# Two-stage decoder: chunked retention, then windowed attention over shared keys

A Trainium2 kernel in Tile, and a series of changes to it. Each change is traced through the code, then its result is given.

`phase_a` walks units of one 512-row group and one of four retention heads: `main` normalises and transposes rows and projects q, k, v and the gate, `ret` runs chunked retention with a carried state `S32`, and `out_a` projects the result, adds it to x1 and, on the last head, stores x1 in the DRAM tiles `xmid`. `phase_b` reads `xmid`, builds shared keys and values per group, and for each of two kv heads runs 128-wide windowed softmax attention with bias and sinks, a gate and an output projection into `out`. Operands of most matmuls are split into a high and a low float32r part, so a product usually takes three matmuls. Projections accumulate in the four `pp` banks, everything else on the matrix engine uses the four `rr` banks, and `drive` interleaves two generators so that their instructions are written alternately. Semaphores are generated from the tile accesses, and each tag's slot count limits how many of its tiles are live.

## The inputs

The reference program's inputs, by name, type and shape:

~~~text
x: float32 [1, 2048, 1024]
a_norm_g: float32 [1, 1024]
a_w_in: float32 [1, 1024, 6144]
a_w_out: float32 [1, 2048, 1024]
kv_norm_g: float32 [1024]
w_kv: float32 [1024, 256]
k_norm_g: float32 [64]
rel_bias: float32 [32, 16]
b_norm_g: float32 [1, 1024]
b_w_in: float32 [1, 1024, 2048]
b_q_norm_g: float32 [1, 64]
b_sinks: float32 [1, 16]
b_w_out: float32 [1, 1024, 1024]
~~~

## The kernel

This version passes the check below.

~~~python
import math
from contextlib import ExitStack
import numpy as np
import concourse.bass as bass
import concourse.tile as tile
from concourse import mybir
from concourse.masks import make_identity
from concourse._compat import with_exitstack
F32 = mybir.dt.float32
F32R = mybir.dt.float32r
BF16 = mybir.dt.bfloat16
AF = mybir.ActivationFunctionType
ALU = mybir.AluOpType
AX = mybir.AxisListType
P = 128
D = 1024
KT = D // P
T = 512
MT = T // P
RH = 4
DK = 256
DV = 512
HD = 64
QH = 16
KVH = 2
GQ = QH // KVH
EPS = 1e-6
RB, WB, PB = 2, 2, 3
NBUCK = 32
WINDOW = 128
def drive(main, side, ratio):
    main_on = side_on = True
    while main_on or side_on:
        for _ in range(ratio):
            if main_on:
                main_on = next(main, "end") != "end"
        if side_on:
            side_on = next(side, "end") != "end"
@with_exitstack
def tile_yoco(ctx, tc, x, w_a, wo_a, w_kv, w_b, wo_b, ag, kvg, bg, kng, qng,
              relb, sinks, cos_t, sin_t, mask_t, vdec, epsd, onehot, out):
    nc = tc.nc
    S = x.shape[0]
    NG = S // T
    gamC = [float((1.0 - 2.0 ** (-5.0 - h)) ** 128) for h in range(RH)]
    dram = ctx.enter_context(tc.tile_pool(name="dram", bufs=1, space=bass.MemoryType.DRAM))
    const = ctx.enter_context(tc.tile_pool(name="const", bufs=1))
    xtp = ctx.enter_context(tc.tile_pool(name="xtp", bufs=1))
    wp = ctx.enter_context(tc.tile_pool(name="wp", bufs=3))
    x1p = ctx.enter_context(tc.tile_pool(name="x1p", bufs=MT))
    small = ctx.enter_context(tc.tile_pool(name="small", bufs=4))
    pp = ctx.enter_context(tc.tile_pool(name="pp", bufs=4, space=bass.MemoryType.PSUM))
    rr = ctx.enter_context(tc.tile_pool(name="rr", bufs=4, space=bass.MemoryType.PSUM))
    xmid = [dram.tile([P, D], F32, name=f"xmid{i}") for i in range(S // P)]
    ident = const.tile([P, P], F32, name="ident")
    make_identity(nc, ident)
    ident_r = const.tile([P, P], F32R, name="ident_r")
    nc.vector.tensor_copy(ident_r, ident)
    neghalf = const.tile([P, GQ], F32, name="neghalf")
    nc.vector.memset(neghalf, -0.5)
    def bank(name):
        return rr.tile([P, 512], F32, tag="rr", name=name)
    def rsqrt_mean(ss, n, width, name, eps=EPS):
        r = small.tile([P, width], F32, tag=f"r{width}", name=f"r_{name}")
        nc.gpsimd.tensor_scalar(r, ss, 1.0 / n, eps, op0=ALU.mult, op1=ALU.add)
        nc.gpsimd.tensor_tensor(r, r, neghalf[:, :width], op=ALU.pow)
        return r
    def wload(src, cols, name, kscale=None):
        kn = 1024 // cols
        raw = wp.tile([P, kn, cols], F32, tag="raw", bufs=RB, name=f"raw_{name}")
        nc.sync.dma_start(raw, src)
        hi = wp.tile([P, kn, cols], F32R, tag="whi", bufs=WB, name=f"whi_{name}")
        lo = wp.tile([P, kn, cols], F32R, tag="wlo", bufs=WB, name=f"wlo_{name}")
        if kscale is None:
            nc.scalar.copy(hi, raw)
            nc.vector.tensor_tensor(lo, raw, hi.bitcast(F32), op=ALU.subtract)
        else:
            for k in range(kn):
                nc.scalar.mul(hi[:, k, :], raw[:, k, :], kscale[:, k : k + 1])
                nc.vector.scalar_tensor_tensor(
                    lo[:, k, :], raw[:, k, :], kscale[:, k : k + 1], hi[:, k, :].bitcast(F32),
                    op0=ALU.mult, op1=ALU.subtract)
        return hi, lo
    def proj(src, nk, xhi, xlo, feat, evac, name, kscale=None, cols=512):
        kn = 1024 // cols
        bk = [pp.tile([P, 512], F32, tag="pp", name=f"pp_{name}_{m}") for m in range(4)]
        for kp in range(nk // kn):
            hi, lo = wload(src[kp], cols, f"{name}_{kp}",
                           None if kscale is None else kscale[:, kp * kn : (kp + 1) * kn])
            for kk in range(kn):
                k = kp * kn + kk
                st, sp = k == 0, k == nk - 1
                for m in range(4):
                    sl = slice(m * P, (m + 1) * P)
                    o = bk[m][:, :cols]
                    if feat:
                        nc.tensor.matmul(o, hi[:, kk, sl], xhi[:, k, :], start=st, stop=False)
                        nc.tensor.matmul(o, hi[:, kk, sl], xlo[:, k, :], start=False, stop=False)
                        nc.tensor.matmul(o, lo[:, kk, sl], xhi[:, k, :], start=False, stop=sp)
                    else:
                        nc.tensor.matmul(o, xhi[:, k, sl], hi[:, kk, :], start=st, stop=False)
                        nc.tensor.matmul(o, xhi[:, k, sl], lo[:, kk, :], start=False, stop=False)
                        nc.tensor.matmul(o, xlo[:, k, sl], hi[:, kk, :], start=False, stop=sp)
            yield
        for m in range(4):
            evac(m, bk[m])
        yield
    def prep(rows, g, gb, name):
        xhi = xtp.tile([P, KT, T], F32R, tag="xhi", name=f"xhi_{name}")
        xlo = xtp.tile([P, KT, T], F32R, tag="xlo", name=f"xlo_{name}")
        for m in range(MT):
            xin = wp.tile([P, D], F32, tag="raw", bufs=RB, name=f"xin_{name}_{m}")
            nc.sync.dma_start(xin, rows(m))
            junk = small.tile([P, D], BF16, tag="junk", bufs=1, name=f"jx_{name}_{m}")
            ss = small.tile([P, 1], F32, tag="ss1", name=f"ssx_{name}_{m}")
            nc.scalar.activation(junk, xin, AF.Square, accum_out=ss)
            r = rsqrt_mean(ss, D, 1, f"x_{name}_{m}")
            if gb is None:
                nc.vector.tensor_scalar_mul(xin, xin, r)
            else:
                nc.vector.scalar_tensor_tensor(xin, xin, r, gb, op0=ALU.mult, op1=ALU.mult)
            sl = slice(m * P, (m + 1) * P)
            for half in range(2):
                tp = bank(f"xt_{name}_{m}_{half}")
                for k in range(4):
                    kk = half * 4 + k
                    nc.tensor.transpose(tp[:, k * P : (k + 1) * P],
                                        xin[:, kk * P : (kk + 1) * P], ident)
                t3 = tp.rearrange("p (k t) -> p k t", k=4)
                ks = slice(half * 4, half * 4 + 4)
                nc.scalar.copy(xhi[:, ks, sl], t3)
                nc.vector.tensor_tensor(xlo[:, ks, sl], t3, xhi[:, ks, sl].bitcast(F32),
                                        op=ALU.subtract)
            yield
        return xhi, xlo
    def out_proj(src, ohi, olo, x1, dst, name):
        for half in range(2):
            hs = slice(half * 512, (half + 1) * 512)
            def evac(m, ps):
                nc.vector.tensor_tensor(x1[m][:, hs], x1[m][:, hs], ps, op=ALU.add)
                if dst is not None and half == 1:
                    nc.sync.dma_start(dst(m), x1[m])
            yield from proj(src[half], 4, ohi, olo, False, evac, f"{name}_{half}")
    def load_x1(rows, name):
        x1 = []
        for m in range(MT):
            t = x1p.tile([P, D], F32, tag="x1", name=f"x1_{name}_{m}")
            nc.sync.dma_start(t, rows(m))
            x1.append(t)
        return x1
    def phase_a(pa):
        cst = pa["const"]
        p1, p2, vp, gp = pa["p1"], pa["p2"], pa["v"], pa["g"]
        agb = cst.tile([P, D], F32, name="agb")
        nc.sync.dma_start(agb, ag.partition_broadcast(P))
        mask = cst.tile([P, P], F32, name="mask")
        nc.sync.dma_start(mask, mask_t)
        vd = cst.tile([P, RH], F32, name="vd")
        nc.sync.dma_start(vd, vdec)
        ep = cst.tile([P, RH], F32, name="ep")
        nc.sync.dma_start(ep, epsd)
        S32 = [cst.tile([P, 2, DV], F32, name=f"S{h}") for h in range(RH)]
        units = [(g, h) for g in range(NG) for h in range(RH)]
        nu = len(units)
        st = {}
        def main(u):
            g, h = units[u]
            n = f"a{u}"
            if h == 0:
                xt = yield from prep(lambda m: x[(g * MT + m) * P : (g * MT + m + 1) * P, :],
                                     g, agb, n)
                cs = p1.tile([P, T], F32, tag="cos", name=f"cos_{n}")
                sn = p1.tile([P, T], F32, tag="sin", name=f"sin_{n}")
                nc.sync.dma_start(cs, cos_t[:, g * T : (g + 1) * T])
                nc.sync.dma_start(sn, sin_t[:, g * T : (g + 1) * T])
                st["g"] = (xt, cs, sn)
            (xhi, xlo), cs, sn = st["g"]
            q = p2.tile([P, 2, T], F32, tag="q", name=f"q_{n}")
            k = p2.tile([P, 2, T], F32, tag="k", name=f"k_{n}")
            held = []
            def evac_qk(m, ps):
                held.append(ps)
                if m % 2:
                    dst = (q, k)[m // 2]
                    p_1, p_2 = held[m - 1], held[m]
                    t = [p2.tile([P, T], F32, tag="th", name=f"th_{n}_{m}_{i}") for i in range(2)]
                    nc.vector.tensor_tensor(dst[:, 0, :], p_1, cs, op=ALU.mult)
                    nc.vector.tensor_tensor(t[1], p_1, sn, op=ALU.mult)
                    nc.vector.tensor_tensor(t[0], p_2, sn, op=ALU.mult)
                    nc.vector.tensor_tensor(dst[:, 1, :], p_2, cs, op=ALU.mult)
                    nc.vector.tensor_tensor(dst[:, 0, :], dst[:, 0, :], t[0], op=ALU.subtract)
                    nc.vector.tensor_tensor(dst[:, 1, :], dst[:, 1, :], t[1], op=ALU.add)
            yield from proj(w_a[h, 0], KT, xhi, xlo, True, evac_qk, f"{n}qk")
            vhi, vlo, gate = [], [], []
            def evac_v(m, ps):
                a = vp.tile([P, DV], F32R, tag="vhi", name=f"vhi_{n}_{m}")
                b = vp.tile([P, DV], F32R, tag="vlo", name=f"vlo_{n}_{m}")
                nc.scalar.mul(a, ps, vd[:, h : h + 1])
                nc.vector.scalar_tensor_tensor(b, ps, vd[:, h : h + 1], a.bitcast(F32),
                                               op0=ALU.mult, op1=ALU.subtract)
                vhi.append(a)
                vlo.append(b)
            yield from proj(w_a[h, 1], KT, xhi, xlo, False, evac_v, f"{n}v")
            def evac_g(m, ps):
                a = gp.tile([P, DV], F32, tag="gate", name=f"gate_{n}_{m}")
                nc.scalar.activation(a, ps, AF.Silu)
                gate.append(a)
            yield from proj(w_a[h, 2], KT, xhi, xlo, False, evac_g, f"{n}g")
            st[u] = (q, k, vhi, vlo, gate)
        def ret(u):
            g, h = units[u]
            n = f"r{u}"
            q, k, vhi, vlo, gate = st.pop(u)
            if h == 0:
                st["x1"] = load_x1(lambda m: x[(g * MT + m) * P : (g * MT + m + 1) * P, :], n)
            ohi = p1.tile([P, 4, T], F32R, tag="ohi", name=f"ohi_{n}")
            olo = p1.tile([P, 4, T], F32R, tag="olo", name=f"olo_{n}")
            sp = bank(f"sc_{n}")
            for c in range(MT):
                sl = slice(c * P, (c + 1) * P)
                for d in range(2):
                    nc.tensor.matmul(sp[:, sl], k[:, d, sl], q[:, d, sl], start=d == 0, stop=d == 1)
            s = p1.tile([P, MT, P], F32, tag="s", name=f"s_{n}")
            nc.vector.tensor_tensor(s, sp.rearrange("p (c i) -> p c i", c=MT),
                                    mask.unsqueeze(1).to_broadcast([P, MT, P]), op=ALU.mult)
            shi = p1.tile([P, MT, P], F32R, tag="shi", name=f"shi_{n}")
            slo = p1.tile([P, MT, P], F32R, tag="slo", name=f"slo_{n}")
            nc.scalar.copy(shi, s)
            nc.vector.tensor_tensor(slo, s, shi.bitcast(F32), op=ALU.subtract)
            qhi = p1.tile([P, 2, T], F32R, tag="qhi", name=f"qhi_{n}")
            qlo = p1.tile([P, 2, T], F32R, tag="qlo", name=f"qlo_{n}")
            nc.scalar.copy(qhi, q)
            nc.vector.tensor_tensor(qlo, q, qhi.bitcast(F32), op=ALU.subtract)
            for c in range(MT):
                C = g * MT + c
                first, last = C == 0, C == NG * MT - 1
                sl = slice(c * P, (c + 1) * P)
                if c % 2 == 0 and not (C + 1 == NG * MT - 1 and False):
                    kp = bank(f"kt_{n}_{c}")
                    for cc in range(2):
                        for d in range(2):
                            nc.tensor.transpose(
                                kp[:, cc * DK + d * P : cc * DK + (d + 1) * P],
                                k[:, d, (c + cc) * P : (c + cc + 1) * P], ident)
                    khi = p2.tile([P, 2, DK], F32R, tag="khi", name=f"khi_{n}_{c}")
                    klo = p2.tile([P, 2, DK], F32R, tag="klo", name=f"klo_{n}_{c}")
                    k3 = kp.rearrange("p (c d) -> p c d", c=2)
                    nc.scalar.mul(khi, k3, gamC[h])
                    nc.vector.scalar_tensor_tensor(klo, k3, gamC[h], khi.bitcast(F32),
                                                   op0=ALU.mult, op1=ALU.subtract)
                dl = []
                if not last:
                    for d in range(2):
                        ps = bank(f"dl_{n}_{c}_{d}")
                        ds_ = slice(d * P, (d + 1) * P)
                        kh, kl = khi[:, c % 2, ds_], klo[:, c % 2, ds_]
                        nc.tensor.matmul(ps, kh, vhi[c], start=True, stop=False)
                        nc.tensor.matmul(ps, kh, vlo[c], start=False, stop=False)
                        nc.tensor.matmul(ps, kl, vhi[c], start=False, stop=True)
                        dl.append(ps)
                op = bank(f"o_{n}_{c}")
                if not first:
                    Shi, Slo = st["S", h]
                    for d in range(2):
                        nc.tensor.matmul(op, qhi[:, d, sl], Shi[:, d, :], start=d == 0, stop=False)
                        nc.tensor.matmul(op, qhi[:, d, sl], Slo[:, d, :], start=False, stop=False)
                        nc.tensor.matmul(op, qlo[:, d, sl], Shi[:, d, :], start=False, stop=False)
                nc.tensor.matmul(op, shi[:, c, :], vhi[c], start=first, stop=False)
                nc.tensor.matmul(op, shi[:, c, :], vlo[c], start=False, stop=False)
                nc.tensor.matmul(op, slo[:, c, :], vhi[c], start=False, stop=True)
                if not last:
                    for d in range(2):
                        if first:
                            nc.vector.tensor_copy(S32[h][:, d, :], dl[d])
                        else:
                            nc.vector.scalar_tensor_tensor(S32[h][:, d, :], S32[h][:, d, :],
                                                           gamC[h], dl[d], op0=ALU.mult, op1=ALU.add)
                    if c < MT - 1:
                        split_state(h, f"{n}_{c}")
                junk = small.tile([P, D], BF16, tag="junk", bufs=1, name=f"jo_{n}_{c}")
                ss = small.tile([P, 1], F32, tag="ss1", name=f"sso_{n}_{c}")
                nc.scalar.activation(junk[:, :DV], op, AF.Square, accum_out=ss)
                r = rsqrt_mean(ss, DV, 1, f"o_{n}_{c}", eps=ep[:, h : h + 1])
                og = gate[c]
                nc.vector.scalar_tensor_tensor(og, op, r, og, op0=ALU.mult, op1=ALU.mult)
                tp = bank(f"ot_{n}_{c}")
                for e in range(4):
                    nc.tensor.transpose(tp[:, e * P : (e + 1) * P], og[:, e * P : (e + 1) * P], ident)
                t3 = tp.rearrange("p (k t) -> p k t", k=4)
                nc.scalar.copy(ohi[:, :, sl], t3)
                nc.vector.tensor_tensor(olo[:, :, sl], t3, ohi[:, :, sl].bitcast(F32), op=ALU.subtract)
                yield
            if u + 1 < nu and (units[u + 1][0] > 0):
                split_state(units[u + 1][1], n)
            st["o", u] = (ohi, olo, st["x1"])
        def out_a(u):
            g, h = units[u]
            dst = None
            if h == RH - 1:
                dst = lambda m: xmid[g * MT + m]
            yield from out_proj(wo_a[h], *st.pop(("o", u)), dst, f"ao{u}")
        def split_state(h, n):
            a = p1.tile([P, 2, DV], F32R, tag="Shi", name=f"Shi_{n}")
            b = p1.tile([P, 2, DV], F32R, tag="Slo", name=f"Slo_{n}")
            nc.scalar.copy(a, S32[h])
            nc.vector.tensor_tensor(b, S32[h], a.bitcast(F32), op=ALU.subtract)
            st["S", h] = (a, b)
        for _ in main(0):
            pass
        for u in range(nu):
            drive(main(u + 1) if u + 1 < nu else iter(()), ret(u), 2)
            for _ in out_a(u):
                pass
    def phase_b(pb):
        cst = pb["const"]
        p1, p2 = pb["p1"], pb["p2"]
        kvgs = cst.tile([P, KT], F32, name="kvgs")
        nc.sync.dma_start(kvgs, kvg)
        bgs = cst.tile([P, KT], F32, name="bgs")
        nc.sync.dma_start(bgs, bg)
        gq = cst.tile([P, HD], F32, name="gq")
        gk = cst.tile([P, HD], F32, name="gk")
        nc.sync.dma_start(gq, qng.partition_broadcast(P))
        nc.sync.dma_start(gk, kng.partition_broadcast(P))
        nc.vector.scalar_tensor_tensor(gk, gk, HD ** -0.5, gq, op0=ALU.mult, op1=ALU.mult)
        snk = cst.tile([P, QH], F32, name="snk")
        nc.sync.dma_start(snk, sinks.partition_broadcast(P))
        bias = cst.tile([P, QH, 2 * P], F32, name="bias")
        nc.sync.dma_start(bias, bass.AP(tensor=bdr.tensor, offset=bdr.offset + P - 1,
                                        ap=[[383, P], [P * 384, QH], [1, 2 * P]]))
        units = [(g, kv) for g in range(NG) for kv in range(KVH)]
        nu = len(units)
        st = {}
        def main(u):
            g, kv = units[u]
            n = f"b{u}"
            if kv == 0:
                st["xt"] = yield from prep(lambda m: xmid[g * MT + m], g, None, n)
                xhi, xlo = st["xt"]
                kst = p2.tile([P, KVH * 2, MT, P], F32R, tag="kst", name=f"kst_{n}")
                vst = p2.tile([P, MT, KVH * HD], F32, tag="vst", name=f"vst_{n}")
                st["kv", g] = (kst, vst)
                def evac_kv(m, ps):
                    sq = p1.tile([P, 512], F32, tag="qn", name=f"sqk_{n}_{m}")
                    nc.scalar.activation(sq[:, : KVH * HD], ps[:, : KVH * HD], AF.Square)
                    ss = small.tile([P, GQ], F32, tag="ss8", name=f"ssk_{n}_{m}")
                    nc.vector.tensor_reduce(ss[:, :KVH], sq[:, : KVH * HD].rearrange("p (h d) -> p h d", d=HD),
                                            axis=AX.X, op=ALU.add)
                    r = rsqrt_mean(ss[:, :KVH], HD, KVH, f"k_{n}_{m}")
                    kn = p1.tile([P, 512], F32, tag="qn", name=f"kn_{n}_{m}")[
                        :, : KVH * HD].rearrange("p (h d) -> p h d", d=HD)
                    for v_ in range(KVH):
                        nc.vector.scalar_tensor_tensor(kn[:, v_, :], ps[:, v_ * HD : (v_ + 1) * HD],
                                                       r[:, v_ : v_ + 1], gk, op0=ALU.mult, op1=ALU.mult)
                    nc.scalar.copy(vst[:, m, :], ps[:, KVH * HD : 2 * KVH * HD])
                    kd = p1.tile([P, GQ, 2 * HD], F32R, tag="qs", name=f"kd_{n}_{m}")[:, : 2 * KVH, :].rearrange(
                        "p (a b) d -> p a b d", b=2)
                    nc.scalar.copy(kd[:, :, 0, 0:HD], kn)
                    nc.vector.tensor_tensor(kd[:, :, 1, 0:HD], kn, kd[:, :, 0, 0:HD].bitcast(F32),
                                            op=ALU.subtract)
                    nc.vector.tensor_copy(kd[:, :, :, HD : 2 * HD], kd[:, :, :, 0:HD].bitcast(F32))
                    tp = bank(f"ktp_{n}_{m}")
                    tr = tp.bitcast(F32R)
                    for j in range(4):
                        nc.tensor.transpose(tr[:, j * P : (j + 1) * P], kd[:, j // 2, j % 2, :], ident_r)
                    nc.vector.tensor_copy(kst[:, :, m, :], tp.rearrange("p (a t) -> p a t", a=4))
                yield from proj(w_kv, KT, xhi, xlo, False, evac_kv, f"{n}kv", kscale=kvgs, cols=256)
            xhi, xlo = st["xt"]
            qst = []
            def evac_q(m, ps):
                sq = p1.tile([P, 512], F32, tag="qn", name=f"sq_{n}_{m}")
                nc.scalar.activation(sq, ps, AF.Square)
                ss = small.tile([P, GQ], F32, tag="ss8", name=f"ssq_{n}_{m}")
                nc.vector.tensor_reduce(ss, sq.rearrange("p (h d) -> p h d", d=HD), axis=AX.X, op=ALU.add)
                r = rsqrt_mean(ss, HD, GQ, f"q_{n}_{m}")
                qn = p1.tile([P, 512], F32, tag="qn", name=f"qn_{n}_{m}").rearrange(
                    "p (h d) -> p h d", d=HD)
                nc.vector.tensor_tensor(qn, ps.rearrange("p (h d) -> p h d", d=HD),
                                        r.unsqueeze(2).to_broadcast([P, GQ, HD]), op=ALU.mult)
                qs = p1.tile([P, GQ, 2 * HD], F32R, tag="qs", name=f"qs_{n}_{m}")
                nc.scalar.copy(qs[:, :, 0:HD], qn)
                nc.vector.tensor_tensor(qs[:, :, HD : 2 * HD], qn, qs[:, :, 0:HD].bitcast(F32),
                                        op=ALU.subtract)
                qT = p1.tile([P, GQ, P], F32R, tag="qst", bufs=7, name=f"qst_{n}_{m}")
                qst.append(qT)
                for half in range(2):
                    tp = bank(f"qtp_{n}_{m}_{half}")
                    tr = tp.bitcast(F32R)
                    for j in range(4):
                        nc.tensor.transpose(tr[:, j * P : (j + 1) * P], qs[:, half * 4 + j, :], ident_r)
                    dst = qT[:, half * 4 : half * 4 + 4, :]
                    t3 = tp.rearrange("p (a t) -> p a t", a=4)
                    if half:
                        nc.vector.tensor_copy(dst, t3)
                    else:
                        nc.scalar.copy(dst, t3)
            yield from proj(w_b[kv, 0], KT, xhi, xlo, False, evac_q, f"{n}q", kscale=bgs)
            st[u] = (qst, st["kv", g], st.get(("kv", g - 1)))
        def gates(u):
            n = f"b{u}"
            kv = units[u][1]
            xhi, xlo = st["xt"]
            gate = p2.tile([P, 4, T], F32, tag="gate", name=f"gate_{n}")
            st["gate", u] = gate
            def evac_g(m, ps):
                nc.scalar.activation(gate[:, m, :], ps, AF.Silu)
            yield from proj(w_b[kv, 1], KT, xhi, xlo, True, evac_g, f"{n}g", kscale=bgs)
        def attn(u):
            g, kv = units[u]
            n = f"t{u}"
            qst, cur, prev = st.pop(u)
            gate = st.pop(("gate", u))
            if kv == 0:
                st["x1"] = load_x1(lambda m: xmid[g * MT + m], n)
            ohi = p1.tile([P, 4, T], F32R, tag="ohi", name=f"ohi_{n}")
            olo = p1.tile([P, 4, T], F32R, tag="olo", name=f"olo_{n}")
            for m in range(MT):
                sl = slice(m * P, (m + 1) * P)
                b0 = 1 if g * MT + m == 0 else 0
                nb = 2 - b0
                w = nb * P
                if m:
                    runs = [(cur, m - 1, 2, 0)]
                elif b0:
                    runs = [(cur, 0, 1, 0)]
                else:
                    runs = [(prev, MT - 1, 1, 0), (cur, 0, 1, P)]
                mx = small.tile([P, GQ], F32, tag="mx", name=f"mx_{n}_{m}")
                nm = small.tile([P, GQ], F32, tag="nm", name=f"nm_{n}_{m}")
                es = small.tile([P, GQ], F32, tag="es", name=f"es_{n}_{m}")
                den = small.tile([P, GQ], F32, tag="den", name=f"den_{n}_{m}")
                snv = snk[:, kv * GQ : (kv + 1) * GQ]
                pT = {}
                for par in range(2):
                    pt = p1.tile([P, 4, 2 * P], F32, tag="P", bufs=PB, name=f"P_{n}_{m}_{par}")
                    hs = slice(4 * par, 4 * par + 4)
                    for j in range(4):
                        h = 2 * j + par
                        if j % 2 == 0:
                            sp = bank(f"s_{n}_{m}_{h}")
                        o = sp[:, (j % 2) * 256 : (j % 2) * 256 + w]
                        for (kt, _), kb, kn, c0 in runs:
                            for hl in range(2):
                                nc.tensor.matmul(o[:, c0 : c0 + kn * P], qst[m][:, h, :],
                                                 kt[:, kv * 2 + hl, kb : kb + kn, :],
                                                 start=hl == 0, stop=hl == 1)
                        nc.vector.tensor_tensor_reduce(
                            out=pt[:, j, :w], in0=o, in1=bias[:, kv * GQ + h, b0 * P :],
                            scale=1.0, scalar=snv[:, h : h + 1],
                            op0=ALU.add, op1=ALU.max, accum_out=mx[:, 4 * par + j : 4 * par + j + 1])
                    nc.vector.tensor_scalar_mul(nm[:, hs], mx[:, hs], -1.0)
                    for j in range(4):
                        c = 4 * par + j
                        nc.scalar.activation(pt[:, j, :w], pt[:, j, :w], AF.Exp,
                                             bias=nm[:, c : c + 1], accum_out=den[:, c : c + 1])
                    sn = snv.rearrange("p (j t) -> p t j", t=2)[:, par, :]
                    nc.vector.tensor_tensor(es[:, hs], sn, mx[:, hs], op=ALU.subtract)
                    nc.scalar.activation(es[:, hs], es[:, hs], AF.Exp)
                    nc.vector.tensor_tensor(den[:, hs], den[:, hs], es[:, hs], op=ALU.add)
                    nc.vector.reciprocal(den[:, hs], den[:, hs])
                    for j in range(4):
                        c = 4 * par + j
                        nc.vector.tensor_scalar_mul(pt[:, j, :w], pt[:, j, :w], den[:, c : c + 1])
                    for b in range(nb):
                        tp = bank(f"pT_{n}_{m}_{b}_{par}")
                        for j in range(4):
                            nc.tensor.transpose(tp[:, j * P : (j + 1) * P],
                                                pt[:, j, b * P : (b + 1) * P], ident)
                        t = p2.tile([P, 512], F32, tag=f"pT{par}", name=f"pTs_{n}_{m}_{b}_{par}")
                        if b:
                            nc.vector.tensor_copy(t, tp)
                        else:
                            nc.scalar.copy(t, tp)
                        pT[b, par] = t
                    yield
                op = bank(f"o_{n}_{m}")
                for b in range(nb):
                    blk = m - 1 + b0 + b
                    vv = (cur if blk >= 0 else prev)[1][:, blk % MT, kv * HD : (kv + 1) * HD]
                    for par in range(2):
                        nc.tensor.matmul(op[par * HD : (par + 1) * HD, :], vv, pT[b, par],
                                         start=b == 0, stop=b == nb - 1)
                og = p1.tile([P, 4, P], F32, tag="og", name=f"og_{n}_{m}")
                nc.vector.tensor_tensor(og, op.rearrange("p (a t) -> p a t", a=4), gate[:, :, sl],
                                        op=ALU.mult)
                nc.scalar.copy(ohi[:, :, sl], og)
                nc.vector.tensor_tensor(olo[:, :, sl], og, ohi[:, :, sl].bitcast(F32), op=ALU.subtract)
                yield
            st["o", u] = (ohi, olo, st["x1"])
        def out_b(u):
            g, kv = units[u]
            dst = None
            if kv == KVH - 1:
                dst = lambda m: out[(g * MT + m) * P : (g * MT + m + 1) * P, :]
            yield from out_proj(wo_b[kv], *st.pop(("o", u)), dst, f"bo{u}")
        def filler(u):
            if u > 0:
                yield from out_b(u - 1)
            if u + 1 < nu:
                yield from main(u + 1)
                yield from gates(u + 1)
        for _ in main(0):
            pass
        for _ in gates(0):
            pass
        for u in range(nu):
            drive(filler(u), attn(u), 1)
        for _ in out_b(nu - 1):
            pass
    with tc.tile_pool(name="setup", bufs=1) as sp_:
        oh = sp_.tile([NBUCK + 1, 384], F32, name="oh")
        nc.scalar.dma_start(oh, onehot)
        rb = sp_.tile([NBUCK + 1, QH], F32, name="rb")
        nc.vector.memset(rb, 1.0)
        nc.scalar.dma_start(rb[:NBUCK, :], relb)
        bp = bank("biasp")
        nc.tensor.matmul(bp[:QH, :384], rb, oh, start=True, stop=True)
        bsb = sp_.tile([QH, 384], F32, name="bsb")
        nc.vector.tensor_copy(bsb, bp[:QH, :384])
        bdr = dram.tile([QH, P, 384], F32, name="bdr")
        nc.scalar.dma_start(bdr, bsb.unsqueeze(1).to_broadcast([QH, P, 384]))
    with ExitStack() as es:
        mk = lambda name, bufs: es.enter_context(tc.tile_pool(name=name, bufs=bufs))
        phase_a(dict(const=mk("ca", 1), p1=mk("a1", 1), p2=mk("a2", 2), v=mk("av", 5), g=mk("ag", 4)))
    with ExitStack() as es:
        mk = lambda name, bufs: es.enter_context(tc.tile_pool(name=name, bufs=bufs))
        phase_b(dict(const=mk("cb", 1), p1=mk("b1", 1), p2=mk("b2", 2)))
def _xpos(seq):
    f = np.float32
    lin = np.arange(128, dtype=f) * (f(1) / f(127))
    lin[-1] = 1
    angle = (f(1) / np.power(10000.0, lin.astype(float)).astype(f)).astype(f)
    ph = (np.arange(seq, dtype=f)[:, None] * angle).astype(f).astype(float)
    return (np.ascontiguousarray(np.cos(ph).T.astype(f)), np.ascontiguousarray(np.sin(ph).T.astype(f)))
def _onehot():
    f = np.float32
    oh = np.zeros((NBUCK + 1, 384), f)
    for xx in range(384):
        dist = 255 - xx
        if not 0 <= dist < WINDOW:
            oh[NBUCK, xx] = -1e30
            continue
        me = NBUCK // 2
        if dist < me:
            b = dist
        else:
            v = np.log(f(dist) / f(me)) / f(math.log(128 / me)) * f(NBUCK - me)
            b = min(me + int(v), NBUCK - 1)
        oh[b, xx] = 1.0
    return oh
def _tiles(w):
    k, c = w.shape
    kn = 1024 // c
    return w.reshape(k // (kn * 128), kn, 128, c).transpose(0, 2, 1, 3)
def _layout(inputs):
    g = {k: np.asarray(v) for k, v in inputs.items()}
    seq = g["x"].shape[1]
    w = g["a_w_in"][0]
    a = []
    for h in range(RH):
        cols = []
        for base in (h * DK, D + h * DK):
            cols += [np.arange(base, base + DK, 2), np.arange(base + 1, base + DK, 2)]
        a.append([_tiles(w[:, np.concatenate(cols)]),
                  _tiles(w[:, 2 * D + h * DV : 2 * D + (h + 1) * DV]),
                  _tiles(w[:, 4 * D + h * DV : 4 * D + (h + 1) * DV])])
    wo = g["a_w_out"][0]
    bw, bo = g["b_w_in"][0], g["b_w_out"][0]
    h_ = np.arange(RH)
    gam = 1.0 - 2.0 ** (-5.0 - h_)
    idx = np.arange(128)[:, None] + 1.0
    cos, sin = _xpos(seq)
    arr = {
        "x": g["x"][0],
        "w_a": np.array(a),
        "wo_a": np.array([[_tiles(wo[h * 512 : (h + 1) * 512, c * 512 : (c + 1) * 512]) for c in range(2)]
                          for h in range(RH)]),
        "w_kv": _tiles(g["w_kv"]),
        "w_b": np.array([[_tiles(bw[:, s * D + kv * 512 : s * D + (kv + 1) * 512]) for s in range(2)]
                         for kv in range(KVH)]),
        "wo_b": np.array([[_tiles(bo[kv * 512 : (kv + 1) * 512, c * 512 : (c + 1) * 512]) for c in range(2)]
                          for kv in range(KVH)]),
        "ag": g["a_norm_g"][0],
        "kvg": g["kv_norm_g"].reshape(KT, P).T,
        "bg": g["b_norm_g"][0].reshape(KT, P).T,
        "kng": g["k_norm_g"],
        "qng": g["b_q_norm_g"][0],
        "relb": g["rel_bias"],
        "sinks": g["b_sinks"][0],
        "cos_t": cos,
        "sin_t": sin,
        "mask_t": np.triu(np.ones((128, 128), np.float32)),
        "vdec": (gam[None, :] ** -idx * DK ** -0.5).astype(np.float32),
        "epsd": (EPS * gam[None, :] ** (-2 * idx)).astype(np.float32),
        "onehot": _onehot(),
    }
    return {k: np.ascontiguousarray(v) for k, v in arr.items()}
def kernel(**inputs):
    import concourse.bacc as _bacc
    from concourse.bass_utils import run_bass_kernel_spmd as _run
    arrays = _layout(inputs)
    nc = _bacc.Bacc("TRN2", target_bir_lowering=False, num_devices=1)
    args = [nc.dram_tensor(f"in_{k}", v.shape, mybir.dt.from_np(v.dtype), kind="ExternalInput").ap()
            for k, v in arrays.items()]
    o = nc.dram_tensor("out_y", arrays["x"].shape, F32, kind="ExternalOutput").ap()
    with tile.TileContext(nc) as tc:
        tile_yoco(tc, *args, o)
    r = _run(nc, [{f"in_{k}": v for k, v in arrays.items()}], core_ids=[0])
    return r.results[0]["out_y"][None]
~~~

## The check

Each version is built for the chip and then run in the instruction-level simulator with its race detector on. The run must end, and the outputs must be finite and agree with the reference within bounds. A version can fail by a data race (a PSUM bank conflict among them), a semaphore race, a deadlock, NaN or inf, wrong values, a read of memory that it has not written, or a refusal by the build. The simulator fills memory that was never written with NaN and refuses most reads of bytes that still belong to an earlier tile. Tile gives a tile its slot at its first write; tiles of one tag take their slots in the order in which the code first writes them, while other ready work may be reordered; a deadlock over slots is found when the kernel is built.

## Change 1, to the kernel above

~~~diff
--- before.py
+++ after.py
@@ -25,7 +25,7 @@
 KVH = 2
 GQ = QH // KVH
 EPS = 1e-6
-RB, WB, PB = 2, 2, 3
+RB, WB, PB = 2, 2, 2
 NBUCK = 32
 WINDOW = 128
 def drive(main, side, ratio):
~~~

The change lowers PB from 3 to 2, so the tag "P" in attn has two slots in place of three. Two things are to be checked: whether every read of a pt tile can finish before the pt tile two places later needs its slot, without a wait that closes a cycle, and whether the filler's use of the rr banks leaves the transposes that release pt able to proceed.

Each `pt` is first written by `nc.vector.tensor_tensor_reduce`, changed in place by the `AF.Exp` activation and `tensor_scalar_mul`, and read last by the transposes into `tp`. All of this stands in one pass of `for par in range(2)`, before its `yield`. When the code first writes the tile two places later, the same `par` of `m + 1`, every access of this one is already written. The slot wait points only at earlier code.

The transposes take `tp` from the four `rr` banks. The filler takes such banks in `prep`, `evac_kv` and `evac_q`, and copies each out before its next `yield`, so none is carried into a step of `attn`. In `attn`, `tp` goes to `t`, whose tag has two slots per `par`, filled by b = 0 and 1 and freed by the `op` matmuls of the same `m`. `op` is freed by `og`, and `og` by the copies into `ohi` and `olo`, which wait for `out_b(u - 1)`. That projection uses `pp`, `wp` and `x1` tiles, no `rr` bank and no "P" slot, so no circle closes.

Verdict: it passes the check.

Result: the version passed the check.

## Change 2, to the kernel above

~~~diff
--- before.py
+++ after.py
@@ -25,7 +25,7 @@
 KVH = 2
 GQ = QH // KVH
 EPS = 1e-6
-RB, WB, PB = 2, 2, 3
+RB, WB, PB = 3, 2, 2
 NBUCK = 32
 WINDOW = 128
 def drive(main, side, ratio):
~~~

The change raises RB from 2 to 3 and lowers PB from 3 to 2, giving the tag "raw" a third slot and the tag "P" one fewer. Two things are to be checked: whether the pools of phase_a and of phase_b each fit in SBUF with the larger wp, and whether two slots of "P" let attn write each pt tile after its predecessor's last read.

The tag "raw" holds 4 KiB tiles, so `wp` takes (3 + 2 + 2) × 4 = 28 KiB. `const` and `small` come to 4.2, `xtp` to 32 and `x1p` to 16. `phase_a` adds 20.6 for `ca`, 42 for `a1`, 28 for `a2`, 20 for `av` and 8 for `ag`: 198.7 KiB in all. Those five are closed before `phase_b` adds 16.6 for `cb`, 60 for `b1` with two "P" slots, and 44 for `b2`: 200.8 KiB. The Trainium skill, page "SBUF — State Buffer", gives about 208 KiB usable per partition, so both phases fit.

`pt` is first written by `tensor_tensor_reduce` and last read by the transposes in `for b in range(nb)`, inside one pass over `par`. With two slots, (m, par) gives its slot to (m + 1, par), whose first write is written after those transposes. Beyond the values in `pt`, the transposes wait for an `rr` bank. Each generator writes the read that frees a bank in the step that fills it, and an `og` that stands behind `ohi` and `olo` waits for `out_b(u - 1)`, which uses no `rr` bank and no "P" slot. Each `pt` is therefore released by work that does not need its successor.

Verdict: it passes the check.

Result: the version passed the check.

## Change 3, to the kernel above

~~~diff
--- before.py
+++ after.py
@@ -368,13 +368,12 @@
             xhi, xlo = st["xt"]
             qst = []
             def evac_q(m, ps):
-                sq = p1.tile([P, 512], F32, tag="qn", name=f"sq_{n}_{m}")
+                sq = p1.tile([P, 512], F32, tag="sq", name=f"sq_{n}_{m}")
                 nc.scalar.activation(sq, ps, AF.Square)
                 ss = small.tile([P, GQ], F32, tag="ss8", name=f"ssq_{n}_{m}")
                 nc.vector.tensor_reduce(ss, sq.rearrange("p (h d) -> p h d", d=HD), axis=AX.X, op=ALU.add)
                 r = rsqrt_mean(ss, HD, GQ, f"q_{n}_{m}")
-                qn = p1.tile([P, 512], F32, tag="qn", name=f"qn_{n}_{m}").rearrange(
-                    "p (h d) -> p h d", d=HD)
+                qn = p1.tile([P, GQ, HD], F32, tag="qn", name=f"qn_{n}_{m}")
                 nc.vector.tensor_tensor(qn, ps.rearrange("p (h d) -> p h d", d=HD),
                                         r.unsqueeze(2).to_broadcast([P, GQ, HD]), op=ALU.mult)
                 qs = p1.tile([P, GQ, 2 * HD], F32R, tag="qs", name=f"qs_{n}_{m}")
~~~

The change gives sq in evac_q its own tag "sq" in p1 and allocates qn directly with shape [P, GQ, HD] instead of rearranging it. Two things are to be checked: whether phase_b's pools still fit in SBUF with the added slot, and whether the three-dimensional qn can share the single "qn" slot with the [P, 512] tiles of evac_kv.

The new tag "sq" holds one tile of 512 fp32 values, 2 KiB. `b1` then has "sq" 2, "qn" 2, "qs" 4, "qst" 28, "ohi" and "olo" 16, "P" 12 and "og" 2, which is 66 KiB. With `cb` at 16.6, `b2` at 44, `wp` at 24, `xtp` at 32, `x1p` at 16 and 4.2 for `const` and `small`, 202.8 KiB are open together. The Trainium skill, page "SBUF — State Buffer", leaves about 208 KiB per partition, so the pools fit.

`[P, GQ, HD]` is 8 × 64 = 512 values, 2048 bytes, the size of the `[P, 512]` tiles, and its row-major order is the order that `"p (h d) -> p h d"` gave. In `evac_kv` the squares are read by `tensor_reduce` before `kn` is written, and `kn` is read by the copy and the subtraction into `kd`. In `evac_q` the new `qn` is read by the copy and the subtraction into `qs`. Each use ends before the next first write of "qn", and `attn` takes none, so one slot serves them in order.

Verdict: it passes the check.

Result: the version passed the check.

## Change 4, on top of change 2

~~~diff
--- before.py
+++ after.py
@@ -400,7 +400,7 @@
             n = f"b{u}"
             kv = units[u][1]
             xhi, xlo = st["xt"]
-            gate = p2.tile([P, 4, T], F32, tag="gate", name=f"gate_{n}")
+            gate = p1.tile([P, 4, T], F32, tag="gate", name=f"gate_{n}")
             st["gate", u] = gate
             def evac_g(m, ps):
                 nc.scalar.activation(gate[:, m, :], ps, AF.Silu)
@@ -432,7 +432,7 @@
                 snv = snk[:, kv * GQ : (kv + 1) * GQ]
                 pT = {}
                 for par in range(2):
-                    pt = p1.tile([P, 4, 2 * P], F32, tag="P", bufs=PB, name=f"P_{n}_{m}_{par}")
+                    pt = p1.tile([P, 4, 2 * P], F32, tag="P", bufs=2, name=f"P_{n}_{m}_{par}")
                     hs = slice(4 * par, 4 * par + 4)
                     for j in range(4):
                         h = 2 * j + par
~~~

The change moves the gate tile of phase_b from p2 to p1, leaving one slot, and writes the slot count of "P" as a literal 2. Two things are to be checked: whether attn(u) can finish reading its gate while evac_g of gates(u + 1) waits for that slot, and whether the literal leaves the pt tiles the slot count that PB gave them.

`attn(u)` yields twelve times and reads `gate[:, :, sl]` in its steps 3, 6, 9 and 12. `drive(filler(u), attn(u), 1)` gives each one step in turn. At u = 0 the filler has no `out_b`; `main(1)` has kv = 1 and takes five steps, four weight passes and `evac_q`, and `gates(1)` takes five more. Its `evac_g` is step 10, written before `attn(0)` makes its last gate read in step 12, so with one slot it waits for that read.

While it waits it holds the four `pp` banks. Steps 10 to 12 of `attn(0)` use `rr` banks and `qst`, `kst`, `vst`, "P", "pT", "og", `ohi`, `olo` and `small` tiles, none of which the waiting activation holds, and `evac_g` is the last work of `filler(0)`, so no other user of `pp` is written before step 12. The wait ends. For u > 0, `out_b` adds six steps and `evac_g` comes at step 16 or later, after all twelve of `attn(u)`.

The version it starts from sets `RB, WB, PB = 3, 2, 2`. The literal `bufs=2` is the same count: two slots, each `pt` used up within one pass over `par`.

Verdict: it passes the check.

Result: the version passed the check.

## Change 5, on top of change 1

~~~diff
--- before.py
+++ after.py
@@ -292,13 +292,10 @@
                 yield
             if u + 1 < nu and (units[u + 1][0] > 0):
                 split_state(units[u + 1][1], n)
-            st["o", u] = (ohi, olo, st["x1"])
-        def out_a(u):
-            g, h = units[u]
             dst = None
             if h == RH - 1:
                 dst = lambda m: xmid[g * MT + m]
-            yield from out_proj(wo_a[h], *st.pop(("o", u)), dst, f"ao{u}")
+            yield from out_proj(wo_a[h], ohi, olo, st["x1"], dst, f"ao{u}")
         def split_state(h, n):
             a = p1.tile([P, 2, DV], F32R, tag="Shi", name=f"Shi_{n}")
             b = p1.tile([P, 2, DV], F32R, tag="Slo", name=f"Slo_{n}")
@@ -309,8 +306,6 @@
             pass
         for u in range(nu):
             drive(main(u + 1) if u + 1 < nu else iter(()), ret(u), 2)
-            for _ in out_a(u):
-                pass
     def phase_b(pb):
         cst = pb["const"]
         p1, p2 = pb["p1"], pb["p2"]
@@ -400,7 +395,7 @@
             n = f"b{u}"
             kv = units[u][1]
             xhi, xlo = st["xt"]
-            gate = p2.tile([P, 4, T], F32, tag="gate", name=f"gate_{n}")
+            gate = p1.tile([P, 4, T], F32, tag="gate", name=f"gate_{n}")
             st["gate", u] = gate
             def evac_g(m, ps):
                 nc.scalar.activation(gate[:, m, :], ps, AF.Silu)
~~~

The change moves the out_proj call from out_a into ret, so drive interleaves it with main(u + 1), and moves phase_b's gate tile to p1. Two things are to be checked: whether attn(u) can release the single gate slot while gates(u + 1) waits, and whether two interleaved proj generators can share the four pp banks and the whi and wlo slots without a cycle of waits.

At u = 0, `evac_g` of `gates(1)` is the filler's tenth step and `attn(0)` reads its gate last in step 12. The activation waits holding `pp` banks; `attn` uses `rr` banks, and nothing in `filler(0)` follows. The single gate slot is released.

In `phase_a`, `drive` gives `main(1)` two steps for each step of `ret(0)`. Head 1 needs no `prep`, so steps 1 to 5 project q and k, 6 to 10 project v, and the gate projection starts at 11. `ret(0)` spends four steps on its chunks. Its fifth, written after step 10, starts `out_proj`: the first weight pass takes all four `pp` banks, to be kept until the evacuation after the second pass. Steps 11 and 12 then load the gate's first two weight tiles, which fill both "whi" slots.

The gate's matmuls need `pp` banks, all four held by the out projection. Its evacuation needs its second pass, whose "whi" tile needs a slot. Both are held for the gate's matmuls, and the circle is closed.

Verdict: it deadlocks.

Result: the version deadlocked.

~~~text
DeadlockException: Deadlock detected!
Tile cos_a4_3052 (needed by I-3054, InstDMACopy from kernel.py::174) is waiting for a slot of tag 'cos' of pool 'a1' (bufs=1); all of that tag's slots are held by cos_a0_239.
Tile sin_a4_3053 (needed by I-3055, InstDMACopy from kernel.py::175) is waiting for a slot of tag 'sin' of pool 'a1' (bufs=1); all of that tag's slots are held by sin_a0_240.
Tile x1_r4_0_3761 (needed by I-3762, InstDMACopy from kernel.py::148) is waiting for a slot of tag 'x1' of pool 'x1p' (bufs=4); all of that tag's slots are held by x1_r0_0_723, x1_r0_1_725, x1_r0_2_727, x1_r0_3_729.
Tile pp_a1g_0_1162 (needed by I-1172, InstMatmult from kernel.py::101) is waiting for a slot of tag 'pp' of pool 'pp' (bufs=4); all of that tag's slots are held by pp_ao0_0_0_1128, pp_ao0_0_1_1129, pp_ao0_0_2_1130, pp_ao0_0_3_1131.
[cut]
~~~

## Change 6, on top of change 2

~~~diff
--- before.py
+++ after.py
@@ -67,10 +67,10 @@
         return r
     def wload(src, cols, name, kscale=None):
         kn = 1024 // cols
-        raw = wp.tile([P, kn, cols], F32, tag="raw", bufs=RB, name=f"raw_{name}")
+        raw = wp.tile([P, kn, cols], F32, tag="raw", name=f"raw_{name}")
         nc.sync.dma_start(raw, src)
-        hi = wp.tile([P, kn, cols], F32R, tag="whi", bufs=WB, name=f"whi_{name}")
-        lo = wp.tile([P, kn, cols], F32R, tag="wlo", bufs=WB, name=f"wlo_{name}")
+        hi = wp.tile([P, kn, cols], F32R, tag="whi", name=f"whi_{name}")
+        lo = wp.tile([P, kn, cols], F32R, tag="wlo", name=f"wlo_{name}")
         if kscale is None:
             nc.scalar.copy(hi, raw)
             nc.vector.tensor_tensor(lo, raw, hi.bitcast(F32), op=ALU.subtract)
@@ -109,7 +109,7 @@
         xhi = xtp.tile([P, KT, T], F32R, tag="xhi", name=f"xhi_{name}")
         xlo = xtp.tile([P, KT, T], F32R, tag="xlo", name=f"xlo_{name}")
         for m in range(MT):
-            xin = wp.tile([P, D], F32, tag="raw", bufs=RB, name=f"xin_{name}_{m}")
+            xin = wp.tile([P, D], F32, tag="raw", name=f"xin_{name}_{m}")
             nc.sync.dma_start(xin, rows(m))
             junk = small.tile([P, D], BF16, tag="junk", bufs=1, name=f"jx_{name}_{m}")
             ss = small.tile([P, 1], F32, tag="ss1", name=f"ssx_{name}_{m}")
~~~

The change drops the explicit bufs from raw, xin, hi and lo, so their tags take the default of wp, which is 3. Two things are to be checked: whether the pools of phase_a and phase_b each fit in SBUF with the resulting slots of "whi" and "wlo", and whether the shared "raw" slots still serve prep and wload in the order of their first writes.

`wp` is opened with `bufs=3`, so "raw", "whi" and "wlo" each get three 4 KiB slots: 36 KiB, where RB = 3 and WB = 2 gave 28. In `phase_a`, `const` and `small` 4.2, `xtp` 32, `x1p` 16, `ca` 20.6, `a1` 42, `a2` 28, `av` 20 and `ag` 8 bring the sum to 206.7 KiB. The Trainium skill, page "SBUF — State Buffer", gives 224 − 16 = 208, so that phase fits.

In `phase_b` the pools opened ahead of `b2` are `const` and `small` 4.2, `xtp` 32, `wp` 36, `x1p` 16, `cb` 16.6 and `b1` 60, together 164.8 KiB. `b2` holds two slots each of `kst` 8, `vst` 2, `gate` 8, `pT0` 2 and `pT1` 2, which is 44 KiB. About 43.2 remain. Leaving out the padding of the smallest tiles, the sum is still 208.5.

The "raw" slots are three in both versions, and each `xin` or `raw` is used up before the next is first written, so their order holds. The build has no room for `b2` and stops there.

Verdict: the build refuses it.

Result: the version was refused by the build.

~~~text
ValueError: Not enough space for pool "b2" with 44 kb per partition, max_allocated=0 in MemoryType.SB. There was 43.0625 kb per partition left
  Pool allocated at kernel.py:526
  line 607, in kernel: tile_yoco(tc, *args, o)
~~~

## Change 7, on top of change 3

~~~diff
--- before.py
+++ after.py
@@ -25,7 +25,7 @@
 KVH = 2
 GQ = QH // KVH
 EPS = 1e-6
-RB, WB, PB = 2, 2, 3
+RB, WB, PB = 2, 2, 2
 NBUCK = 32
 WINDOW = 128
 def drive(main, side, ratio):
@@ -67,10 +67,10 @@
         return r
     def wload(src, cols, name, kscale=None):
         kn = 1024 // cols
-        raw = wp.tile([P, kn, cols], F32, tag="raw", bufs=RB, name=f"raw_{name}")
+        raw = wp.tile([P, kn, cols], F32, tag="raw", name=f"raw_{name}")
         nc.sync.dma_start(raw, src)
-        hi = wp.tile([P, kn, cols], F32R, tag="whi", bufs=WB, name=f"whi_{name}")
-        lo = wp.tile([P, kn, cols], F32R, tag="wlo", bufs=WB, name=f"wlo_{name}")
+        hi = wp.tile([P, kn, cols], F32R, tag="whi", name=f"whi_{name}")
+        lo = wp.tile([P, kn, cols], F32R, tag="wlo", name=f"wlo_{name}")
         if kscale is None:
             nc.scalar.copy(hi, raw)
             nc.vector.tensor_tensor(lo, raw, hi.bitcast(F32), op=ALU.subtract)
@@ -109,7 +109,7 @@
         xhi = xtp.tile([P, KT, T], F32R, tag="xhi", name=f"xhi_{name}")
         xlo = xtp.tile([P, KT, T], F32R, tag="xlo", name=f"xlo_{name}")
         for m in range(MT):
-            xin = wp.tile([P, D], F32, tag="raw", bufs=RB, name=f"xin_{name}_{m}")
+            xin = wp.tile([P, D], F32, tag="raw", name=f"xin_{name}_{m}")
             nc.sync.dma_start(xin, rows(m))
             junk = small.tile([P, D], BF16, tag="junk", bufs=1, name=f"jx_{name}_{m}")
             ss = small.tile([P, 1], F32, tag="ss1", name=f"ssx_{name}_{m}")
@@ -341,14 +341,13 @@
                 vst = p2.tile([P, MT, KVH * HD], F32, tag="vst", name=f"vst_{n}")
                 st["kv", g] = (kst, vst)
                 def evac_kv(m, ps):
-                    sq = p1.tile([P, 512], F32, tag="qn", name=f"sqk_{n}_{m}")
+                    sq = p1.tile([P, 512], F32, tag="sq", name=f"sqk_{n}_{m}")
                     nc.scalar.activation(sq[:, : KVH * HD], ps[:, : KVH * HD], AF.Square)
                     ss = small.tile([P, GQ], F32, tag="ss8", name=f"ssk_{n}_{m}")
                     nc.vector.tensor_reduce(ss[:, :KVH], sq[:, : KVH * HD].rearrange("p (h d) -> p h d", d=HD),
                                             axis=AX.X, op=ALU.add)
                     r = rsqrt_mean(ss[:, :KVH], HD, KVH, f"k_{n}_{m}")
-                    kn = p1.tile([P, 512], F32, tag="qn", name=f"kn_{n}_{m}")[
-                        :, : KVH * HD].rearrange("p (h d) -> p h d", d=HD)
+                    kn = p1.tile([P, GQ, HD], F32, tag="qn", name=f"kn_{n}_{m}")[:, :KVH, :]
                     for v_ in range(KVH):
                         nc.vector.scalar_tensor_tensor(kn[:, v_, :], ps[:, v_ * HD : (v_ + 1) * HD],
                                                        r[:, v_ : v_ + 1], gk, op0=ALU.mult, op1=ALU.mult)
~~~

The change sets PB to 2, lets raw, xin, hi and lo take wp's default of 3 slots, and gives evac_kv the "sq" tag and a sliced three-dimensional kn. Two things are to be checked: whether kn[:, :KVH, :] covers the elements that evac_kv writes and later reads, and whether all pools open during phase_b fit in SBUF together.

`kn` is now the first KVH = 2 rows of a `[P, GQ, HD]` tile: 2 × 64 values at the start of the row. The loop over `v_` writes `kn[:, 0, :]` and `kn[:, 1, :]`, and the copy and the subtraction into `kd` read exactly these 128. The squares in "sq" are written and reduced over the same `KVH * HD` = 128 columns. The slice covers every element used.

Without `bufs`, "raw", "whi" and "wlo" take the 3 of `wp`, nine slots of 4 KiB: 36 KiB. `b1` holds "sq" 2, "qn" 2, "qs" 4, "qst" 28, "ohi" and "olo" 16, "P" 8 at PB = 2 and "og" 2, which is 62. With `const` and `small` 4.2, `xtp` 32, `x1p` 16 and `cb` 16.6, 166.8 KiB are taken ahead of `b2`.

The Trainium skill, page "SBUF — State Buffer", gives about 208 KiB per partition, so 41.2 remain. `b2` needs two slots each of `kst` 8, `vst` 2, `gate` 8, `pT0` 2 and `pT1` 2: 44 KiB. `phase_a`, at 206.7, fits; the build stops at `b2`.

Verdict: the build refuses it.

Result: the version was refused by the build.

~~~text
ValueError: Not enough space for pool "b2" with 44 kb per partition, max_allocated=0 in MemoryType.SB. There was 41.0625 kb per partition left
  Pool allocated at kernel.py:524
  line 605, in kernel: tile_yoco(tc, *args, o)
~~~
